# A change to a kernel

A Trainium2 kernel in raw Bass. Each change is traced through the code before it is run; then its result is given, and at the end why.

## The inputs

From the reference program:

~~~python
D_MODEL = 2048
BATCH = 1
SEQ = 256
DEPTH = 1
MEM_LEN = 256
HEAD_DIM = 128
DIFF_HEADS = 8
DIFF_HALF = HEAD_DIM // 2
DIFF_WIDTH = DIFF_HEADS * HEAD_DIM
MOBA_HEADS = 8
MOBA_WIDTH = MOBA_HEADS * HEAD_DIM
D_MIX = DIFF_WIDTH + MOBA_WIDTH
IN_COLS = 3 * DIFF_WIDTH + 3 * MOBA_WIDTH + D_MIX
MOBA_BLOCK = 256
MOBA_TOPK = 3
MOBA_Q_CHUNK = 32
DENSE_Q_BLOCK = 128
MEM_HEADS = 4
MEM_WIDTH = MEM_HEADS * HEAD_DIM
EPS = 1e-6
SPLITS = [DIFF_WIDTH, 2 * DIFF_WIDTH, 3 * DIFF_WIDTH,
          3 * DIFF_WIDTH + MOBA_WIDTH, 3 * DIFF_WIDTH + 2 * MOBA_WIDTH,
          3 * DIFF_WIDTH + 3 * MOBA_WIDTH]
kernel_name = "hybrid_diffattn_moba_gated_memxattn"
_drawn_inputs = setup_inputs
def setup_inputs(seed: int = 0) -> dict:
    key = jax.random.key(seed)
    ks = jax.random.split(key, 16)
    f32 = jnp.float32
    def w(k, shape, fan_in):
        return jax.random.normal(k, shape, f32) * fan_in ** -0.5
    def gain(k, shape):
        return 1.0 + 0.02 * jax.random.normal(k, shape, f32)
    return {
        "x": jax.random.normal(ks[0], (BATCH, SEQ, D_MODEL), f32),
        "mem": jax.random.normal(ks[1], (BATCH, MEM_LEN, D_MODEL), f32),
        "norm_mix_g": gain(ks[2], (DEPTH, D_MODEL)),
        "w_in": w(ks[3], (DEPTH, D_MODEL, IN_COLS), D_MODEL),
        "lambda_q1": 0.1 * jax.random.normal(ks[4], (DEPTH, DIFF_HALF), f32),
        "lambda_k1": 0.1 * jax.random.normal(ks[5], (DEPTH, DIFF_HALF), f32),
        "lambda_q2": 0.1 * jax.random.normal(ks[6], (DEPTH, DIFF_HALF), f32),
        "lambda_k2": 0.1 * jax.random.normal(ks[7], (DEPTH, DIFF_HALF), f32),
        "subln_g": gain(ks[8], (DEPTH, HEAD_DIM)),
        "w_out": w(ks[9], (DEPTH, D_MIX, D_MODEL), D_MIX),
        "norm_mem_g": gain(ks[10], (DEPTH, D_MODEL)),
        "mem_norm_g": gain(ks[11], (DEPTH, D_MODEL)),
        "w_q_mem": w(ks[12], (DEPTH, D_MODEL, MEM_WIDTH), D_MODEL),
        "w_kv_mem": w(ks[13], (DEPTH, D_MODEL, 2 * MEM_WIDTH), D_MODEL),
        "w_o_mem": w(ks[14], (DEPTH, MEM_WIDTH, D_MODEL), MEM_WIDTH),
        "final_g": gain(ks[15], (D_MODEL,)),
    }
def setup_inputs(seed=0):
    import zlib
    import numpy as np
    out = dict(_drawn_inputs(seed))
    spreads = {}
    factors = {'norm_mix_g': 4.109,
     'lambda_k1': 5.593,
     'lambda_q2': 5.852,
     'subln_g': 8.0,
     'norm_mem_g': 8.0,
     'mem_norm_g': 8.0,
     'final_g': 2.744}
    for name, (base, spread) in spreads.items():
        noise = np.random.default_rng([zlib.crc32(name.encode()), seed]).standard_normal(out[name].shape)
        drawn = base * np.exp(spread * noise) if base else spread * noise
        out[name] = __import__('jax').numpy.asarray(drawn.astype(out[name].dtype))
    for name, factor in factors.items():
        out[name] = (out[name] * factor).astype(out[name].dtype)
    return out
~~~

## The kernel

This version passes the check below. Parts that the changes do not touch are left out, as marked.

~~~python
from contextlib import ExitStack
import concourse.bass as bass
from concourse import mybir
F32 = mybir.dt.float32
F32R = mybir.dt.float32r
I32 = mybir.dt.int32
ACT = mybir.ActivationFunctionType
ALU = mybir.AluOpType
AX = mybir.AxisListType
P = 128
SEQ = 256
DM = 2048
NT = SEQ // P
KO = DM // P
COLS = 512
GK = 4
NG = KO // GK
HEADS = 8
PAIRS = 2 * HEADS // 2
KIND_PAIRS = HEADS // 2
HALF_D = P // 2
PAIR_HALVES = 4 * NG
SPLITS = 4
RAW = 8
EPS = 1e-6
LAM_INIT = 0.2
MASKED = -3.0e38
DIFF_SCALE = float(HALF_D) ** -0.5
HEAD_SCALE = float(P) ** -0.5
RSQRT_SEED = float(0x5F3759DF)
RSQRT_STEPS = 10
class Kind:
    def __init__(self, name, maps, scale, first_pair):
        self.name, self.maps, self.scale, self.first_pair = name, maps, scale, first_pair
        self.diff = maps == 2
DIFF = Kind("diff", 2, DIFF_SCALE, 0)
MOBA = Kind("moba", 1, HEAD_SCALE, KIND_PAIRS)
TAIL = ([("out", 0, g) for g in range(3)] + [("out", 1, g) for g in range(3)]
# ... lines 39 to 42 left out
WO_HALF0 = 2 * len(TAIL)
TAIL_GROUP0 = PAIRS * 2 * NG
TAIL_HALF0 = 2 * TAIL_GROUP0
STREAM = [(what, n, g, hf) for what, n, g in TAIL for hf in range(2)] + [
    ("wo", n, 0, hf) for n in range(4) for hf in range(2)]
BLOCKS = ([("x", 0, 4), ("x", 1, 6), ("x", 2, 4), ("x", 3, 6)]
          + [("mem", 0, 4), ("mem", 1, 6), ("x1", 0, 4), ("mem", 2, 6), ("mem", 3, 4),
             ("x1", 1, 4), ("x1", 2, 4), ("x1", 3, 4)])
BLOCK_AFTER = {5: 4, 6: 5, 8: 6, 9: 7, 10: 8, 11: 9, 14: 10, 19: 11}
WO_PIECES = (((0, 512, 2), (512, 512, 3), (1024, 512, 4), (1536, 512, 5)),
             ((0, 512, 0), (512, 512, 1), (1024, 512, 6), (1536, 256, 7), (1792, 256, 2)))
X_PARTS = ((0, 256), (256, 512), (512, 1024), (1024, 1536), (1536, 2048))
WARM_UP = (5, 4, 2)
def done_at(what, n, g):
    return TAIL_HALF0 + 2 * (TAIL.index((what, n, g)) + 1)
def wait(engine, semaphore, value):
    if isinstance(value, int) and value <= 0:
        return
    engine.wait_ge(semaphore, value)
def program(nc, x, mem, norm_mix_g, w_in, lambda_q1, lambda_k1, lambda_q2, lambda_k2,
            subln_g, w_out, norm_mem_g, mem_norm_g, w_q_mem, w_kv_mem, w_o_mem, final_g, out):
    with ExitStack() as ctx:
        def sbuf(name, shape, dtype=F32):
            return ctx.enter_context(nc.sbuf_tensor(name, shape, dtype))
        def sem(name):
            return ctx.enter_context(nc.semaphore(name))
# ... lines 69 to 78 left out
        mems = sbuf("mems", [P, NT, DM])
# ... lines 80 to 83 left out
        probT = sbuf("probT", [P, 2, 3, P])
# ... lines 85 to 87 left out
        ident = sbuf("ident", [P, P])
# ... lines 89 to 96 left out
        final_gs = w_raw[:, 0:2].rearrange("p h k n -> p (h k n)")
        def carve(tensor, start, *shape):
            size = 1
            for s in shape:
                size *= s
            flat = tensor[:, start:start + size]
            if len(shape) == 1:
                return flat, start + size
            names = "abcd"[:len(shape)]
            view = flat.rearrange(f"p ({' '.join(names)}) -> p {' '.join(names)}",
                                  **{n: s for n, s in zip(names, shape)})
            return view, start + size
        qk_sum, at = carve(pool, 0, 4, SEQ)
        gate_sb, at = carve(pool, at, NT, 2 * P)
        sig_sb, at = carve(pool, at, NT, 2 * P)
        prob_sb, at = carve(pool, at, 2, 2, SEQ + P)
        y_sb, at = carve(pool, at, NT, 2 * P)
        junk, at = carve(pool, at, COLS)
        assert at <= 9 * COLS
        r_rows = y_sb[:, :, 0:P]
        junk_row, _ = carve(pool, 0, DM)
        lam_in, _ = carve(pool, DM, 4, HALF_D)
        lam_prod, _ = carve(pool, DM + 4 * HALF_D, 2, HALF_D)
        qm_sb, at = carve(pool, 0, NT, COLS)
        km_sb, at = carve(pool, at, NT, COLS)
        vm_sb = km_sb
        qmT_sb, at = carve(pool, at, 4, SEQ)
        kmT_sb, at = carve(pool, at, 4, SEQ)
        assert at <= 8 * COLS
        mem_flat = mems[:, :, :].rearrange("p t d -> p (t d)")
        pm_sb, at = carve(mem_flat, 0, NT, 4, SEQ)
        pmT_sb, at = carve(mem_flat, at, NT, 2, 4, P)
        result = mems
        def columns(start, *shape):
            return carve(small, start, *shape)
        x_sq, at = columns(0, NT)
        x_ms, at = columns(at, NT)
        r_x, at = columns(at, NT)
        neg_r_x, at = columns(at, NT)
        r_q = {}
        for kind in (DIFF, MOBA):
            r_q[kind.name], at = columns(at, NT)
        newton, at = columns(at, 4)
        neg_max, at = columns(at, 2, 2, 2)
        exp_sum, at = columns(at, 2, 2, 2)
        inv_sum1, at = columns(at, 2, 2)
        mix, at = columns(at, 2, 2)
        inv_sum0, at = columns(at, 2, 2)
        inv_sq, at = columns(at, 2, 2)
        o_sq, at = columns(at, 2, 2)
        o_ms, at = columns(at, 2, 2)
        r_o, at = columns(at, 2, 2)
        y_scale, at = columns(at, 2, 2)
        lam_dot, at = columns(at, 2)
        lam_exp, at = columns(at, 2)
        neg_lam, at = columns(at, 1)
        mem_sq4, at = columns(at, NT, 4)
        mem_sq, at = columns(at, NT)
        sub_gain, at = columns(at, 1)
        warm, at = columns(at, 1)
        x1_tot, at = columns(at, NT)
        x2_tot, at = columns(at, NT)
        mem_ms, at = columns(at, NT)
        r_mem, at = columns(at, NT)
        x1_sq, at = columns(at, NT, 4)
        x1_ms, at = columns(at, NT)
        r_x1, at = columns(at, NT)
        q_scale, at = columns(at, NT)
        neg_max_m, at = columns(at, NT, 4)
        sum_m, at = columns(at, NT, 4)
        inv_sum_m, at = columns(at, NT, 4)
        x2_sq, at = columns(at, NT, 5)
        x2_base, at = columns(at, NT)
        x2_ms, at = columns(at, NT)
        x2_half, at = columns(at, NT)
        r_x2, at = columns(at, NT)
        assert at <= 160
        ps = ctx.enter_context(nc.psum_tensor("ps", [P, 8, COLS], F32))
        x_loaded = [sem(f"x_loaded{n}") for n in range(len(X_PARTS))]
        mem_loaded = sem("mem_loaded")
# ... lines 177 to 213 left out
        silu_steps = sem("silu_steps")
        qkT_hi_ready = sem("qkT_hi_ready")
        qkT_ready = sem("qkT_ready")
        scores_made = sem("scores_made")
        logits_ready = sem("logits_ready")
        max_ready = sem("max_ready")
        exp_ready = sem("exp_ready")
        mix_steps = sem("mix_steps")
        attn_ready = sem("attn_ready")
        probT_made = sem("probT_made")
        probT_ready = sem("probT_ready")
        pv_made = sem("pv_made")
        o_summed = sem("o_summed")
        y_steps = {"diff": sem("y_steps_diff"), "moba": sem("y_steps_moba")}
        y_ready = sem("y_ready")
        yT_made = sem("yT_made")
        yT_hi_ready = sem("yT_hi_ready")
        yT_ready = sem("yT_ready")
        mem_summed = sem("mem_summed")
# ... lines 233 to 269 left out
        x_tiles = x[0].rearrange("(t p) d -> p t d", p=P)
        mem_tiles = mem[0].rearrange("(t p) d -> p t d", p=P)
        out_tiles = out[0].rearrange("(t p) d -> p t d", p=P)
        block = ctx.enter_context(nc.Block())
        @block.sync
        def _(sp):
            SLABS = {("diff", 0): (0, 1), ("diff", 1): (2, 6), ("moba", 0): (3, 4), ("moba", 1): (5, 7)}
            def load_pair_half(kind, pair, local, n):
                wait(sp, lo_made, PAIR_HALVES * pair + n - RAW + 1)
                for part, slab in enumerate(SLABS[kind.name, n // (2 * NG)]):
                    sp.dma_start(w_raw[:, n % RAW, :, part * 2 * P:(part + 1) * 2 * P],
                                 in_slabs[n % (2 * NG)][:, :, slab, bass.ds(2 * P * local, 2 * P)]
                                 ).then_inc(half_loaded[n % RAW], 16)
            def load_x(n):
                a, b = X_PARTS[n]
                sp.dma_start(xs[:, :, a:b], x_tiles[:, :, a:b]).then_inc(x_loaded[n], 16)
            load_x(0)
            for n in range(PAIR_HALVES):
                load_pair_half(DIFF, 0, 0, n)
                if n in (0, 1, 3, 5):
                    load_x((n + 1) // 2 + 1)
                if n == 5:
                    for row, vec in ((0, norm_mem_g), (KO, mem_norm_g)):
                        sp.dma_start(gains[row:row + KO, :], vec[0].rearrange("(k p) -> k p", p=P)
                                     ).then_inc(gains_loaded, 16)
                    sp.dma_start(gains[2 * KO:2 * KO + 1, :], subln_g).then_inc(gains_loaded, 16)
                if n == 6:
                    for i, vec in enumerate((lambda_q1, lambda_k1, lambda_q2, lambda_k2)):
                        sp.dma_start(lam_in[:, i], vec[0].partition_broadcast(P)).then_inc(lam_loaded, 16)
            with sp.Fori(1, KIND_PAIRS) as j:
                for n in range(PAIR_HALVES):
                    load_pair_half(DIFF, j, j, n)
            with sp.Fori(KIND_PAIRS, PAIRS) as j:
                for n in range(PAIR_HALVES):
                    load_pair_half(MOBA, j, j - KIND_PAIRS, n)
            sp.dma_start(mems[:, :, :], mem_tiles).then_inc(mem_loaded, 16)
            for i, (what, n, g, hf) in enumerate(STREAM):
                first_col = n * COLS + (COLS if what == "vm" else 0)
                sp.wait_ge(lo_made, TAIL_HALF0 + i - RAW + 1)
                for k in range(GK // 2):
                    sp.dma_start(w_raw[:, i % RAW, k], tail_groups[what][2 * g + hf][:, k, first_col:first_col + COLS]
                                 ).then_inc(half_loaded[i % RAW], 16)
            sp.wait_ge(lo_made, TAIL_HALF0 + WO_HALF0 + 2)
            sp.dma_start(final_gs, final_g.partition_broadcast(P)).then_inc(final_g_loaded, 16)
            sp.wait_ge(out_ready[0], 1)
            sp.dma_start(out_tiles[:, 0, :], result[:, 0, :]).then_inc(out_stored, 16)
            for i, (q, engine) in enumerate(((0, 0), (2, 1), (1, 0), (3, 1))):
                sp.wait_ge(out_ready[engine], (2, 1, 3, 2)[i])
                cols = slice(q * COLS, (q + 1) * COLS)
                sp.dma_start(out_tiles[:, 1, cols], result[:, 1, cols]).then_inc(out_stored, 16)
            sp.wait_ge(out_stored, 16 * 5)
        CONSTS = 2 + 2 * HEADS
        @block.gpsimd
        def _(pool_e):
            pool_e.memset(ident[:, :], 0.0).then_inc(ident_ready, 1)
            pool_e.memset(warm, 0.0).then_inc(warm_ready, 1)
            pool_e.iota(dist[:, :], pattern=[[1, SEQ]], base=-P, channel_multiplier=-1,
                        allow_small_or_imprecise_dtypes=True).then_inc(consts_ready, 1)
            pool_e.wait_ge(ident_ready, 1)
            pool_e.affine_select(out=ident[:, :], in_=ident[:, :], compare_op=ALU.not_equal, fill=1.0,
                                 base=0, pattern=[[-1, P]], channel_multiplier=1).then_inc(ident_ready, 1)
            pool_e.wait_ge(consts_ready, 1)
            pool_e.affine_select(out=dist[:, :], in_=dist[:, :], compare_op=ALU.is_ge, fill=MASKED,
                                 base=P, pattern=[[-1, SEQ]], channel_multiplier=1).then_inc(consts_ready, 1)
            for h in range(HEADS):
                for kind in range(2):
                    pool_e.memset(slopes[:, kind * HEADS + h:kind * HEADS + h + 1],
                                  2.0 ** (-8.0 * (h + 1) / HEADS)).then_inc(consts_ready, 1)
            def alibi_pair(j):
                wait(pool_e, max_ready, 2 * j)
                for u in range(2):
                    slope = slopes[:, bass.ds(2 * j + u, 1)].to_broadcast([P, SEQ])
                    pool_e.tensor_tensor(alibi[:, u], dist[:, :], slope, ALU.mult).then_inc(alibi_ready, 1)
            pool_e.wait_ge(consts_ready, CONSTS)
            alibi_pair(0)
            with pool_e.Fori(1, PAIRS) as j:
                alibi_pair(j)
        @block.tensor
        def _(pe):
            def half_group(half, slot, banks, hi, lo, k0, first, last):
                first_half = isinstance(half, int) and half == 0
                if first_half:
                    pe.wait_ge(first_lo, 1)
                else:
                    wait(pe, lo_made, half + 1)
                for k in range(GK // 2):
                    if first_half and k == 1:
                        pe.wait_ge(lo_made, 1)
                    for t in range(NT):
                        tok = slice(t * P, (t + 1) * P)
                        acc = ps[:, banks[t], :]
                        pe.matmul(acc, hi[:, k0 + k, tok], w_hi[:, slot, k], start=first and k == 0, stop=False)
                        pe.matmul(acc, hi[:, k0 + k, tok], w_lo[:, slot, k], start=False, stop=False)
                        m = pe.matmul(acc, lo[:, k0 + k, tok], w_hi[:, slot, k], start=False,
                                      stop=last and k == GK // 2 - 1)
                m.then_inc(half_done, 1)
            def keep_busy(count):
                with pe.Fori(0, count):
                    pe.matmul(ps[:, 2, 0:P], ident[:, :], ident[:, :], start=True, stop=True)
            def transpose_block(b):
                source, n, bank = BLOCKS[b]
                rows_of = {"x": xs, "mem": mems, "x1": xs}[source]
                before = [c for c in range(b) if BLOCKS[c][2] == bank]
                if source == "x" and n > 0:
                    pe.wait_ge(x_loaded[n + 1], 16)
                if source == "mem":
                    pe.wait_ge(mem_loaded, 16)
                if source == "x1":
                    pe.wait_ge(x1_ready, NT * (n + 1))
                if before:
                    pe.wait_ge(block_lo, 2 * (before[-1] + 1))
                for i in range(2):
                    if source == "x" and n == 0:
                        pe.wait_ge(x_loaded[i], 16)
                    for k in range(2):
                        for t in range(NT):
                            col = n * COLS + (2 * i + k) * P
                            m = pe.transpose(ps[:, bank + i, (k * NT + t) * P:(k * NT + t + 1) * P],
                                             rows_of[:, t, col:col + P], ident[:, :])
                    m.then_inc(block_made, 1)
                    if source == "x" and n == 0:
                        keep_busy(WARM_UP[1 + i])
            def project_qk(half, slot, k0, first, last):
# ... lines 393 to 397 left out
                for k in range(GK // 2):
# ... lines 399 to 408 left out
                    for c in range(4):
                        m = pe.matmul(ps[:, c, 0:SEQ], w_lo[:, slot, k, c * P:(c + 1) * P], aT_hi[:, k0 + k, :],
                                      start=False, stop=last and k == GK // 2 - 1)
                m.then_inc(half_done, 1)
            def attend_scores(n, a, kind):
                if n == 10:
                    pe.wait_ge(qkT_ready, 2 * a + 2)
                    for u in range(2):
                        parts = [slice(c * HALF_D, (c + 1) * HALF_D) if kind.diff else slice(0, P)
                                 for c in range(kind.maps)]
                        for lhs, rhs, first, last in ((qT_hi, 0, True, False), (qT_hi, 1, False, False),
                                                      (qT_lo, 0, False, True)):
                            for c, part in enumerate(parts):
                                pe.matmul(ps[:, 2 * u + c, 0:SEQ], lhs[part, u, P:SEQ], kT_parts[part, u, rhs],
                                          start=first, stop=last)
                        for c, part in enumerate(parts):
                            pe.matmul(ps[:, 2 * u + c, SEQ:2 * SEQ], qT_hi[part, u, 0:P],
                                      kT_parts[part, u, :, 0:P], start=True, stop=False)
                        for c, part in enumerate(parts):
                            m = pe.matmul(ps[:, 2 * u + c, SEQ + P:2 * SEQ], qT_lo[part, u, 0:P],
                                          kT_parts[part, u, 0, 0:P], start=False, stop=True)
                        m.then_inc(scores_made, 1)
                if n == 15:
                    wait(pe, yT_ready, a)
                    for u in range(2):
                        pe.wait_ge(attn_ready if kind.diff else exp_ready, 2 * a + u + 1)
                        for i, col in enumerate((SEQ, 0, P)):
                            m = pe.transpose(ps[:, 6 + u, i * P:(i + 1) * P], prob_sb[:, u, 0, col:col + P],
                                             ident[:, :])
                        m.then_inc(probT_made, 1)
            def attend_values(n, a):
                if n == 2:
                    pe.wait_ge(v_ready, 2 * a + 2)
                    for u in range(2):
                        pe.wait_ge(probT_ready, 2 * a + u + 1)
                        head = slice(u * P, (u + 1) * P)
                        for t, i, kt in ((0, 0, 0), (1, 1, 0), (1, 2, 1)):
                            m = pe.matmul(ps[:, 6 + u, t * P:(t + 1) * P], probT[:, u, i], v_sb[:, kt, head],
                                          start=kt == 0, stop=kt == t)
                        m.then_inc(pv_made, 1)
                if n == 7:
                    pe.wait_ge(y_ready, a + 1)
                    for u in range(2):
                        for t in range(NT):
                            m = pe.transpose(ps[:, 6, (u * NT + t) * P:(u * NT + t + 1) * P],
                                             y_sb[:, t, u * P:(u + 1) * P], ident[:, :])
                    m.then_inc(yT_made, 1)
            def pair_window(j, kind, first=False):
                for n in range(PAIR_HALVES):
                    within = n % (2 * NG)
# ... lines 459 to 464 left out
                    if n < PAIR_HALVES // 2:
                        if first:
                            pe.wait_ge(block_lo, n + 1)
                        project_qk(PAIR_HALVES * j + n, n % SPLITS, within * (GK // 2), within == 0,
                                   within == 2 * NG - 1)
                    else:
                        half_group(PAIR_HALVES * j + n, n % SPLITS, (4, 5), aT_hi, aT_lo, within * (GK // 2),
                                   within == 0, within == 2 * NG - 1)
# ... lines 473 to 489 left out
            pe.wait_ge(mix_gain_loaded, 16)
            pe.transpose(ps[:, 3, 0:KO], mix_gain[:, :], ident[0:KO, 0:KO]).then_inc(gainsT_made, 1)
            transpose_block(0)
            pair_window(0, DIFF, True)
# ... lines 494 to 501 left out
            for w, (what, n, g) in enumerate(TAIL):
                if (what, n, g) == ("out", 0, 0):
                    pe.wait_ge(max_ready, 2 * PAIRS)
                if (what, n, g) == ("out", 2, 0):
                    pe.wait_ge(x1_ready, NT * 1)
                if (what, n, g) == ("out", 3, 0):
                    pe.wait_ge(x1_ready, NT * 2)
                if what == "km" and g == 0:
                    pe.wait_ge(x1_ready, NT * 3)
                if what == "vm" and g == 0:
                    pe.wait_ge(x1_ready, NT * 4)
                if what == "qm":
                    b = BLOCKS.index(("x1", g, 4))
                    pe.wait_ge(block_lo, 2 * (max(b, BLOCKS.index(("mem", 2, 6))) + 1))
                hi, lo = operand[what]
                for hf in range(2):
                    if (what, n, g, hf) == ("out", 0, 3, 1):
                        pe.wait_ge(yT_ready, PAIRS)
                    k0 = (g * GK if what in ("out", "km", "vm") else 0) + hf * (GK // 2)
                    half_group(TAIL_HALF0 + 2 * w + hf, (2 * w + hf) % SPLITS, banks_of[what, n], hi, lo, k0,
                               g == 0 and hf == 0, g == NG - 1 and hf == 1)
                    if 2 * w + hf <= 7:
                        attend_values(2 * w + hf, PAIRS - 1)
                if w in BLOCK_AFTER:
                    transpose_block(BLOCK_AFTER[w])
                if (what, n, g) == ("km", 0, 2):
                    pe.wait_ge(qm_ready, NT)
                    for h in range(4):
                        for t in range(NT):
                            m = pe.transpose(ps[:, 4 + h // 2, ((h % 2) * NT + t) * P:((h % 2) * NT + t + 1) * P],
                                             qm_sb[:, t, h * P:(h + 1) * P], ident[:, :])
                        if h % 2:
                            m.then_inc(qmT_made, 1)
                if (what, n, g) == ("vm", 0, 0):
                    pe.wait_ge(km_ready, NT)
                    for h in range(4):
                        for t in range(NT):
                            m = pe.transpose(ps[:, 6 + h // 2, ((h % 2) * NT + t) * P:((h % 2) * NT + t + 1) * P],
                                             km_sb[:, t, h * P:(h + 1) * P], ident[:, :])
                        if h % 2:
                            m.then_inc(kmT_made, 1)
# ... lines 543 to 558 left out
            def memory_output(t):
                pe.wait_ge(pmT_ready[0], t + 1)
                pe.wait_ge(pmT_ready[1], t + 1)
                for h in range(4):
                    head = slice(h * P, (h + 1) * P)
                    for kb in range(2):
                        m = pe.matmul(ps[:, t, head], vm_sb[:, kb, head], pmT_sb[:, t, kb, h],
                                      start=kb == 0, stop=kb == 1)
                m.then_inc(omT_made, 1)
# ... lines 568 to 576 left out
                def split_rows(h):
                    half = 2 * (col // COLS) + h // 2
                    cols = slice(col % COLS, col % COLS + width)
                    if half < SPLITS:
                        return wo_hi[:, half, h % 2, cols], wo_lo[:, half, h % 2, cols]
                    return w_hi[:, half % SPLITS, h % 2, cols], w_lo[:, half % SPLITS, h % 2, cols]
# ... lines 583 to 601 left out
        def _(act):
            def split_hi(half, i, turn, tail=False):
                act.wait_ge(half_loaded[i % RAW], 32 * (turn + i // RAW + 1))
                raw = w_raw[:, i % RAW]
                if tail and i in range(WO_HALF0, WO_HALF0 + SPLITS):
                    act.activation(wo_hi[:, i - WO_HALF0], raw, ACT.Copy).then_inc(hi_made, 1)
                    return
                behind = 2 * SPLITS if tail and i >= WO_HALF0 else SPLITS
                wait(act, half_done, half - behind + 1)
                if isinstance(half, int) and half == 0:
                    act.activation(w_hi[:, 0, 0], raw[:, 0], ACT.Copy).then_inc(first_hi, 1)
                    act.activation(w_hi[:, 0, 1], raw[:, 1], ACT.Copy).then_inc(hi_made, 1)
                    return
                act.activation(w_hi[:, i % SPLITS], raw, ACT.Copy).then_inc(hi_made, 1)
            def block_hi_bank(b, i):
                source, n, bank = BLOCKS[b]
                first_gain = {"x": 0, "x1": KO, "mem": 2 * KO}[source]
                act.wait_ge(block_made, 2 * b + i + 1)
                for k in (2 * i, 2 * i + 1):
                    into = cT_hi[:, k] if source == "x1" else aT_hi[:, GK * n + k]
                    gain = first_gain + GK * n + k
                    m = act.activation(into, ps[:, bank + i, (k % 2) * SEQ:(k % 2 + 1) * SEQ], ACT.Identity,
                                       scale=gainsT[:, gain:gain + 1])
                m.then_inc(block_hi, 1)
            def chunk_b_out(a, t):
                gate = ps[:, 4 + t, 2 * P:4 * P]
                act.activation(sig_sb[:, t], gate, ACT.Exp, scale=neg_r_x[:, t:t + 1])
                act.activation(gate_sb[:, t], gate, ACT.Identity, scale=r_x[:, t:t + 1]).then_inc(gate_ready, 1)
                act.activation(v_sb[:, t], ps[:, 4 + t, 0:2 * P], ACT.Identity, scale=r_x[:, t:t + 1]
                               ).then_inc(v_ready, 1)
            def attend_scores(n, a, kind):
                if n == 8:
                    act.wait_ge(half_done, PAIR_HALVES * a + PAIR_HALVES // 2)
                    wait(act, qkT_ready, 2 * a)
                    act.activation(qk_sum, ps[:, 0:4, SEQ:2 * SEQ], ACT.Copy).then_inc(qk_side_ready, 1)
                if n == 9:
                    act.wait_ge(q_summed, a + 1)
                    act.activation(qT_hi[:, :, :], qk_sum[:, 0:2], ACT.Copy).then_inc(qkT_hi_ready, 1)
                    act.wait_ge(k_summed, a + 1)
                    act.activation(kT_parts[:, :, 0, :], qk_sum[:, 2:4], ACT.Copy).then_inc(qkT_hi_ready, 1)
                if n in (12, 13):
                    u = n - 12
                    act.wait_ge(max_ready, 2 * a + u + 1)
                    for c in range(kind.maps):
                        for t in (1, 0):
                            cols = slice(0, SEQ) if t == 1 else slice(SEQ, SEQ + P)
                            m = act.activation(prob_sb[:, u, c, cols], prob_sb[:, u, c, cols], ACT.Exp,
                                               bias=neg_max[:, u, t, c:c + 1],
                                               accum_out=exp_sum[:, c, u, t:t + 1])
                    m.then_inc(exp_ready, 1)
            def attend_values(n, a, kind):
                if n == 0:
                    act.wait_ge(half_done, PAIR_HALVES * (a + 1))
                    chunk_b_out(a, 0)
                    for u in range(2):
                        act.wait_ge(probT_made, 2 * a + u + 1)
                        act.activation(probT[:, u].rearrange("p i q -> p (i q)"), ps[:, 6 + u, 0:3 * P], ACT.Copy
                                       ).then_inc(probT_ready, 1)
                if n == 1:
                    chunk_b_out(a, 1)
                if n == 4 and kind.diff:
                    for u in range(2):
                        act.wait_ge(pv_made, 2 * a + u + 1)
                        for t in range(NT):
                            m = act.activation(junk[:, (2 * u + t) * P:(2 * u + t + 1) * P],
                                               ps[:, 6 + u, t * P:(t + 1) * P],
                                               ACT.Square, accum_out=o_sq[:, u, t:t + 1])
                        m.then_inc(o_summed, 1)
                if n == 10:
                    gain = sub_gain[:, 0:1] if kind.diff else 1.0
                    act.wait_ge(yT_made, a + 1)
                    act.activation(yT_hi[:, bass.ds(2 * a, 2), :], ps[:, 6, :].rearrange("p (u s) -> p u s", s=SEQ),
                                   ACT.Identity, scale=gain).then_inc(yT_hi_ready, 1)
            def pair_window(j, before, kind):
                for n in range(PAIR_HALVES):
                    split_hi(PAIR_HALVES * j + n + 2, n + 2, 2 * j)
                    attend_values(n, j - 1, before)
                    attend_scores(n, j, kind)
            act.dma_start(mix_gain[:, :], norm_mix_g[0].rearrange("(k p) -> k p", p=P)).then_inc(mix_gain_loaded, 16)
# ... lines 681 to 706 left out
            act.wait_ge(r_x_ready, 1)
            with act.Fori(1, KIND_PAIRS) as j:
                pair_window(j, DIFF, DIFF)
            pair_window(KIND_PAIRS, DIFF, MOBA)
            with act.Fori(KIND_PAIRS + 1, PAIRS) as j:
                pair_window(j, MOBA, MOBA)
            block_half = {2 * w + 2: b for w, b in BLOCK_AFTER.items()}
            for i in range(2 * len(TAIL)):
                split_hi(TAIL_HALF0 + i + 2, i + 2, 2 * PAIRS, True)
                if i <= 11:
                    attend_values(i, PAIRS - 1, MOBA)
                if i in block_half:
                    block_hi_bank(block_half[i], 0)
                if i - 1 in block_half:
                    block_hi_bank(block_half[i - 1], 1)
                if i in (17, 19, 27, 39):
                    n = {17: 0, 19: 1, 27: 2, 39: 3}[i]
                    act.wait_ge(x1_ready, NT * (n + 1))
                    for t in range(NT):
# ... lines 726 to 729 left out
                if i in range(28, 36):
                    t, q = (i - 28) // 4, i % 4
                    if i == 28:
                        act.wait_ge(mem_loaded, 16)
                    act.activation(junk[:, :], mems[:, t, q * COLS:(q + 1) * COLS], ACT.Square,
                                   accum_out=mem_sq4[:, t, q:q + 1]).then_inc(mem_summed, 1)
                    act.wait_ge(mem_summed, i - 27)
# ... lines 737 to 794 left out
        def _(dve):
            def split_lo(half, i, tail=False):
                over_yT = tail and i in range(WO_HALF0, WO_HALF0 + SPLITS)
                hi = wo_hi[:, i - WO_HALF0] if over_yT else w_hi[:, i % SPLITS]
                lo = wo_lo[:, i - WO_HALF0] if over_yT else w_lo[:, i % SPLITS]
                if isinstance(half, int) and half == 0:
                    dve.wait_ge(first_hi, 1)
                    dve.tensor_tensor(lo[:, 0], w_raw[:, 0, 0], hi[:, 0].bitcast(F32), ALU.subtract
                                      ).then_inc(first_lo, 1)
                    dve.wait_ge(hi_made, 1)
                    dve.tensor_tensor(lo[:, 1], w_raw[:, 0, 1], hi[:, 1].bitcast(F32), ALU.subtract
                                      ).then_inc(lo_made, 1)
                    return
                dve.wait_ge(hi_made, half + 1)
                dve.tensor_tensor(lo, w_raw[:, i % RAW], hi.bitcast(F32), ALU.subtract).then_inc(lo_made, 1)
            def block_lo_bank(b, i):
                source, n, bank = BLOCKS[b]
                first_gain = {"x": 0, "x1": KO, "mem": 2 * KO}[source]
                dve.wait_ge(block_hi, 2 * b + i + 1)
                for k in (2 * i, 2 * i + 1):
                    hi, lo = (cT_hi[:, k], cT_lo[:, k]) if source == "x1" else \
                             (aT_hi[:, GK * n + k], aT_lo[:, GK * n + k])
                    gain = first_gain + GK * n + k
                    m = dve.scalar_tensor_tensor(lo, ps[:, bank + i, (k % 2) * SEQ:(k % 2 + 1) * SEQ],
                                                 gainsT[:, gain:gain + 1], hi.bitcast(F32),
                                                 ALU.mult, ALU.subtract)
                m.then_inc(block_lo, 1)
            def rsqrt(y, a, scratch, steps, done):
                dve.tensor_scalar(y.bitcast(I32), a.bitcast(I32), -0.5, RSQRT_SEED, ALU.mult, ALU.add
                                  ).then_inc(steps, 1)
                for i in range(3):
                    dve.wait_ge(steps, done + 3 * i + 1)
                    dve.scalar_tensor_tensor(scratch, a, -0.5, y, ALU.mult, ALU.mult).then_inc(steps, 1)
                    dve.wait_ge(steps, done + 3 * i + 2)
                    dve.tensor_tensor(scratch, scratch, y, ALU.mult).then_inc(steps, 1)
                    dve.wait_ge(steps, done + 3 * i + 3)
                    dve.scalar_tensor_tensor(y, scratch, 1.5, y, ALU.add, ALU.mult).then_inc(steps, 1)
                dve.wait_ge(steps, done + RSQRT_STEPS)
            def silu_piece(a, i):
                t, half = i // 2, slice((i % 2) * P, (i % 2 + 1) * P)
                dve.wait_ge(gate_ready, 2 * a + t + 1)
                s, gate = sig_sb[:, t, half], gate_sb[:, t, half]
                dve.tensor_scalar(s, s, 1.0, None, ALU.add).then_inc(silu_steps, 1)
                dve.wait_ge(silu_steps, 12 * a + 3 * i + 1)
                dve.reciprocal(s, s).then_inc(silu_steps, 1)
                dve.wait_ge(silu_steps, 12 * a + 3 * i + 2)
                dve.tensor_tensor(gate, gate, s, ALU.mult).then_inc(silu_steps, 1)
            def attend_scores(n, a, kind):
# ... lines 843 to 857 left out
                if n in (11, 12):
# ... lines 859 to 871 left out
                    for i, (t, cols) in enumerate(((1, slice(0, SEQ)), (0, slice(SEQ, SEQ + P)))):
                        dve.wait_ge(logits_ready, 6 * a + 3 * u + i + 2)
                        m = dve.tensor_reduce(neg_max[:, u, t, 0:kind.maps], prob_sb[:, u, 0:kind.maps, cols],
                                              axis=AX.X, op=ALU.max, negate=True)
                    m.then_inc(max_ready, 1)
                if n in (13, 14) and kind.diff:
                    u = n - 13
                    dve.wait_ge(exp_ready, 2 * a + u + 1)
                    dve.reciprocal(inv_sum1[:, u], exp_sum[:, 1, u]).then_inc(mix_steps, 1)
                    dve.wait_ge(mix_steps, 4 * local + 2 * u + 1)
# ... lines 882 to 884 left out
                    for t, cols in ((1, slice(0, SEQ)), (0, slice(SEQ, SEQ + P))):
                        m = dve.scalar_tensor_tensor(prob_sb[:, u, 0, cols], prob_sb[:, u, 1, cols],
                                                     mix[:, u, t:t + 1], prob_sb[:, u, 0, cols],
                                                     ALU.mult, ALU.add)
                    m.then_inc(attn_ready, 1)
            def attend_values(n, a, kind):
                local = a - kind.first_pair
                if n in (1, 2, 3, 4):
                    silu_piece(a, n - 1)
                if n == 5:
                    steps = y_steps[kind.name]
                    if kind.diff:
                        done = local * (5 + RSQRT_STEPS)
                        dve.wait_ge(o_summed, 2 * local + 2)
                        dve.reciprocal(inv_sum0, exp_sum[:, 0]).then_inc(steps, 1)
                        dve.wait_ge(steps, done + 1)
                        dve.tensor_tensor(inv_sq, inv_sum0, inv_sum0, ALU.mult).then_inc(steps, 1)
                        dve.wait_ge(steps, done + 2)
                        dve.scalar_tensor_tensor(o_ms, o_sq, 1.0 / P, inv_sq, ALU.mult, ALU.mult
                                                 ).then_inc(steps, 1)
                        dve.wait_ge(steps, done + 3)
                        dve.tensor_scalar(o_ms, o_ms, EPS, None, ALU.add).then_inc(steps, 1)
                        dve.wait_ge(steps, done + 4)
                        flat = "p u t -> p (u t)"
                        rsqrt(r_o.rearrange(flat), o_ms.rearrange(flat), newton, steps, done + 4)
                        dve.tensor_tensor(y_scale, r_o, inv_sum0, ALU.mult).then_inc(steps, 1)
                        dve.wait_ge(steps, done + 5 + RSQRT_STEPS)
                    else:
                        dve.reciprocal(y_scale, exp_sum[:, 0]).then_inc(steps, 1)
                        dve.wait_ge(steps, local + 1)
                if n == 6:
                    dve.wait_ge(pv_made, 2 * a + 2)
                    dve.wait_ge(silu_steps, 12 * a + 12)
                    for u in range(2):
                        for t in range(NT):
                            head = slice(u * P, (u + 1) * P)
                            m = dve.scalar_tensor_tensor(y_sb[:, t, head], ps[:, 6 + u, t * P:(t + 1) * P],
                                                         y_scale[:, u, t:t + 1], gate_sb[:, t, head],
                                                         ALU.mult, ALU.mult)
                    m.then_inc(y_ready, 1)
                if n == 10:
                    gain = sub_gain[:, 0:1] if kind.diff else 1.0
                    hi = yT_hi[:, bass.ds(2 * a, 2), :]
                    lo = yT_lo[:, bass.ds(2 * a, 2), :]
                    dve.wait_ge(yT_hi_ready, a + 1)
                    dve.scalar_tensor_tensor(lo, ps[:, 6, :].rearrange("p (u s) -> p u s", s=SEQ), gain,
                                             hi.bitcast(F32), ALU.mult, ALU.subtract).then_inc(yT_ready, 1)
            def pair_window(j, before, kind):
                for n in range(PAIR_HALVES):
                    split_lo(PAIR_HALVES * j + n + 2, n + 2)
                    attend_values(n, j - 1, before)
                    attend_scores(n, j, kind)
            def row_rms(sums, ms, r, steps, extra):
                dve.tensor_scalar(ms, sums, 1.0 / DM, EPS, ALU.mult, ALU.add).then_inc(steps, 1)
                dve.wait_ge(steps, extra + 1)
                rsqrt(r, ms, newton[:, 0:NT], steps, extra + 1)
# ... lines 941 to 988 left out
                attend_scores(n, 0, DIFF)
            with dve.Fori(1, KIND_PAIRS) as j:
                pair_window(j, DIFF, DIFF)
            pair_window(KIND_PAIRS, DIFF, MOBA)
            with dve.Fori(KIND_PAIRS + 1, PAIRS) as j:
                pair_window(j, MOBA, MOBA)
            block_half = {2 * w + 2: b for w, b in BLOCK_AFTER.items()}
            for i in range(2 * len(TAIL)):
                split_lo(TAIL_HALF0 + i + 2, i + 2, True)
                if i <= 10:
                    attend_values(i, PAIRS - 1, MOBA)
                if i in block_half:
                    block_lo_bank(block_half[i], 0)
                if i - 1 in block_half:
                    block_lo_bank(block_half[i - 1], 1)
                if i in (14, 16, 26, 38):
                    n = {14: 0, 16: 1, 26: 2, 38: 3}[i]
                    dve.wait_ge(half_done, done_at("out", n, 3))
                    for t in range(NT):
# ... lines 1008 to 1069 left out
            for t in range(NT):
# ... lines 1071 to 1097 left out
                for i in range(3):
# ... lines 1099 to 1101 left out
                    dve.scalar_tensor_tensor(y, s, 1.5, y, ALU.add, ALU.mult
                                             ).then_inc(r_x2_steps if i < 2 else r_x2_ready, 1)
                dve.wait_ge(r_x2_ready, t + 1)
                dve.wait_ge(x2_gained, pieces)
# ... lines 1106 to 1108 left out
_INS = ["x", "mem", "norm_mix_g", "w_in", "lambda_q1", "lambda_k1", "lambda_q2", "lambda_k2",
        "subln_g", "w_out", "norm_mem_g", "mem_norm_g", "w_q_mem", "w_kv_mem", "w_o_mem", "final_g"]
def kernel(**inputs):
# ... lines 1112 to 1116 left out
    for name in _INS:
        a = np.ascontiguousarray(inputs[name])
        arrays[f"in_{name}"] = a
        args.append(nc.dram_tensor(f"in_{name}", a.shape, mybir.dt.from_np(a.dtype), kind="ExternalInput").ap())
    out = nc.dram_tensor("out", (1, SEQ, DM), F32, kind="ExternalOutput").ap()
# ... lines 1122 to 1125 left out
~~~

## The check

Each version is built for the chip and then run in the instruction-level simulator with its race detector on. The run must end, and the outputs must be finite and agree with the reference within bounds. A version can fail by a data race, a semaphore race, a deadlock, NaN or inf, wrong values, a read of memory that it has not written, or a refusal by the build. The simulator fills memory that was never written with NaN and refuses most reads of bytes that still belong to an earlier tile.

## Change 1, to the kernel above

~~~diff
--- before.py
+++ after.py
@@ -4,6 +4,7 @@
 F32 = mybir.dt.float32
 F32R = mybir.dt.float32r
 I32 = mybir.dt.int32
+U16 = mybir.dt.uint16
 ACT = mybir.ActivationFunctionType
 ALU = mybir.AluOpType
 AX = mybir.AxisListType
@@ -53,6 +54,8 @@
              ((0, 512, 0), (512, 512, 1), (1024, 512, 6), (1536, 256, 7), (1792, 256, 2)))
 X_PARTS = ((0, 256), (256, 512), (512, 1024), (1024, 1536), (1536, 2048))
 WARM_UP = (5, 4, 2)
+TURN_AT = (9, 10)
+MEM_LOAD_AT = 13
 def done_at(what, n, g):
     return TAIL_HALF0 + 2 * (TAIL.index((what, n, g)) + 1)
 def wait(engine, semaphore, value):
@@ -127,6 +130,10 @@
         pm_sb, at = carve(mem_flat, 0, NT, 4, SEQ)
         pmT_sb, at = carve(mem_flat, at, NT, 2, 4, P)
         result = mems
+        prob_planes, at = carve(mem_flat, 0, 2, SEQ + P)
+        prob_planes = prob_planes.bitcast(U16)
+        probT_planes, at = carve(mem_flat, at, 2, SEQ + P)
+        probT_planes = probT_planes.bitcast(U16)
         def columns(start, *shape):
             return carve(small, start, *shape)
         x_sq, at = columns(0, NT)
@@ -220,7 +227,8 @@
         exp_ready = sem("exp_ready")
         mix_steps = sem("mix_steps")
         attn_ready = sem("attn_ready")
-        probT_made = sem("probT_made")
+        planes_ready = sem("planes_ready")
+        planes_turned = sem("planes_turned")
         probT_ready = sem("probT_ready")
         pv_made = sem("pv_made")
         o_summed = sem("o_summed")
@@ -283,6 +291,11 @@
             def load_x(n):
                 a, b = X_PARTS[n]
                 sp.dma_start(xs[:, :, a:b], x_tiles[:, :, a:b]).then_inc(x_loaded[n], 16)
+            def turn_probabilities(a, u):
+                sp.wait_ge(planes_ready, 2 * a + u + 1)
+                sp.nop(nofuse=True)
+                sp.dma_start_transpose(probT_planes[:, u].rearrange("p (i q) -> p i q", q=P), prob_planes[:, u]
+                                       ).then_inc(planes_turned, 16)
             load_x(0)
             for n in range(PAIR_HALVES):
                 load_pair_half(DIFF, 0, 0, n)
@@ -299,16 +312,24 @@
             with sp.Fori(1, KIND_PAIRS) as j:
                 for n in range(PAIR_HALVES):
                     load_pair_half(DIFF, j, j, n)
+                    if n in TURN_AT:
+                        turn_probabilities(j - 1, n - TURN_AT[0])
             with sp.Fori(KIND_PAIRS, PAIRS) as j:
                 for n in range(PAIR_HALVES):
                     load_pair_half(MOBA, j, j - KIND_PAIRS, n)
-            sp.dma_start(mems[:, :, :], mem_tiles).then_inc(mem_loaded, 16)
+                    if n in TURN_AT:
+                        turn_probabilities(j - 1, n - TURN_AT[0])
             for i, (what, n, g, hf) in enumerate(STREAM):
                 first_col = n * COLS + (COLS if what == "vm" else 0)
                 sp.wait_ge(lo_made, TAIL_HALF0 + i - RAW + 1)
                 for k in range(GK // 2):
                     sp.dma_start(w_raw[:, i % RAW, k], tail_groups[what][2 * g + hf][:, k, first_col:first_col + COLS]
                                  ).then_inc(half_loaded[i % RAW], 16)
+                if i in TURN_AT:
+                    turn_probabilities(PAIRS - 1, i - TURN_AT[0])
+                if i == MEM_LOAD_AT:
+                    sp.wait_ge(probT_ready, 2 * PAIRS)
+                    sp.dma_start(mems[:, :, :], mem_tiles).then_inc(mem_loaded, 16)
             sp.wait_ge(lo_made, TAIL_HALF0 + WO_HALF0 + 2)
             sp.dma_start(final_gs, final_g.partition_broadcast(P)).then_inc(final_g_loaded, 16)
             sp.wait_ge(out_ready[0], 1)
@@ -340,10 +361,19 @@
                 for u in range(2):
                     slope = slopes[:, bass.ds(2 * j + u, 1)].to_broadcast([P, SEQ])
                     pool_e.tensor_tensor(alibi[:, u], dist[:, :], slope, ALU.mult).then_inc(alibi_ready, 1)
+            def merge_probabilities(a):
+                for u in range(2):
+                    pool_e.wait_ge(planes_turned, 32 * a + 16 * (u + 1))
+                    pool_e.nop(nofuse=True)
+                    pool_e.tensor_copy(probT[:, u].rearrange("p i q -> p (i q)").bitcast(U16)
+                                       .rearrange("p (c h) -> p h c", h=2),
+                                       probT_planes[:, u].rearrange("p (h c) -> p h c", h=2)).then_inc(probT_ready, 1)
             pool_e.wait_ge(consts_ready, CONSTS)
             alibi_pair(0)
             with pool_e.Fori(1, PAIRS) as j:
                 alibi_pair(j)
+                merge_probabilities(j - 1)
+            merge_probabilities(PAIRS - 1)
         @block.tensor
         def _(pe):
             def half_group(half, slot, banks, hi, lo, k0, first, last):
@@ -428,25 +458,18 @@
                             m = pe.matmul(ps[:, 2 * u + c, SEQ + P:2 * SEQ], qT_lo[part, u, 0:P],
                                           kT_parts[part, u, 0, 0:P], start=False, stop=True)
                         m.then_inc(scores_made, 1)
-                if n == 15:
+            def attend_values(n, a):
+                if n == 4:
                     wait(pe, yT_ready, a)
-                    for u in range(2):
-                        pe.wait_ge(attn_ready if kind.diff else exp_ready, 2 * a + u + 1)
-                        for i, col in enumerate((SEQ, 0, P)):
-                            m = pe.transpose(ps[:, 6 + u, i * P:(i + 1) * P], prob_sb[:, u, 0, col:col + P],
-                                             ident[:, :])
-                        m.then_inc(probT_made, 1)
-            def attend_values(n, a):
-                if n == 2:
                     pe.wait_ge(v_ready, 2 * a + 2)
                     for u in range(2):
                         pe.wait_ge(probT_ready, 2 * a + u + 1)
                         head = slice(u * P, (u + 1) * P)
-                        for t, i, kt in ((0, 0, 0), (1, 1, 0), (1, 2, 1)):
+                        for t, i, kt in ((0, 2, 0), (1, 0, 0), (1, 1, 1)):
                             m = pe.matmul(ps[:, 6 + u, t * P:(t + 1) * P], probT[:, u, i], v_sb[:, kt, head],
                                           start=kt == 0, stop=kt == t)
                         m.then_inc(pv_made, 1)
-                if n == 7:
+                if n == 9:
                     pe.wait_ge(y_ready, a + 1)
                     for u in range(2):
                         for t in range(NT):
@@ -520,7 +543,7 @@
                     k0 = (g * GK if what in ("out", "km", "vm") else 0) + hf * (GK // 2)
                     half_group(TAIL_HALF0 + 2 * w + hf, (2 * w + hf) % SPLITS, banks_of[what, n], hi, lo, k0,
                                g == 0 and hf == 0, g == NG - 1 and hf == 1)
-                    if 2 * w + hf <= 7:
+                    if 2 * w + hf <= 9:
                         attend_values(2 * w + hf, PAIRS - 1)
                 if w in BLOCK_AFTER:
                     transpose_block(BLOCK_AFTER[w])
@@ -649,17 +672,22 @@
                                                bias=neg_max[:, u, t, c:c + 1],
                                                accum_out=exp_sum[:, c, u, t:t + 1])
                     m.then_inc(exp_ready, 1)
+                if n in (14, 15):
+                    u = n - 14
+                    if kind.diff:
+                        act.wait_ge(attn_ready, 2 * (a - kind.first_pair) + u + 1)
+                    else:
+                        act.wait_ge(exp_ready, 2 * a + u + 1)
+                    act.activation(prob_planes[:, u].rearrange("p (h c) -> p h c", h=2),
+                                   prob_sb[:, u, 0, :].bitcast(U16).rearrange("p (c h) -> p h c", h=2), ACT.Copy
+                                   ).then_inc(planes_ready, 1)
             def attend_values(n, a, kind):
                 if n == 0:
                     act.wait_ge(half_done, PAIR_HALVES * (a + 1))
                     chunk_b_out(a, 0)
-                    for u in range(2):
-                        act.wait_ge(probT_made, 2 * a + u + 1)
-                        act.activation(probT[:, u].rearrange("p i q -> p (i q)"), ps[:, 6 + u, 0:3 * P], ACT.Copy
-                                       ).then_inc(probT_ready, 1)
                 if n == 1:
                     chunk_b_out(a, 1)
-                if n == 4 and kind.diff:
+                if n == 6 and kind.diff:
                     for u in range(2):
                         act.wait_ge(pv_made, 2 * a + u + 1)
                         for t in range(NT):
@@ -667,7 +695,7 @@
                                                ps[:, 6 + u, t * P:(t + 1) * P],
                                                ACT.Square, accum_out=o_sq[:, u, t:t + 1])
                         m.then_inc(o_summed, 1)
-                if n == 10:
+                if n == 12:
                     gain = sub_gain[:, 0:1] if kind.diff else 1.0
                     act.wait_ge(yT_made, a + 1)
                     act.activation(yT_hi[:, bass.ds(2 * a, 2), :], ps[:, 6, :].rearrange("p (u s) -> p u s", s=SEQ),
@@ -713,7 +741,7 @@
             block_half = {2 * w + 2: b for w, b in BLOCK_AFTER.items()}
             for i in range(2 * len(TAIL)):
                 split_hi(TAIL_HALF0 + i + 2, i + 2, 2 * PAIRS, True)
-                if i <= 11:
+                if i <= 12:
                     attend_values(i, PAIRS - 1, MOBA)
                 if i in block_half:
                     block_hi_bank(block_half[i], 0)
@@ -891,7 +919,7 @@
                 local = a - kind.first_pair
                 if n in (1, 2, 3, 4):
                     silu_piece(a, n - 1)
-                if n == 5:
+                if n == 7:
                     steps = y_steps[kind.name]
                     if kind.diff:
                         done = local * (5 + RSQRT_STEPS)
@@ -912,7 +940,7 @@
                     else:
                         dve.reciprocal(y_scale, exp_sum[:, 0]).then_inc(steps, 1)
                         dve.wait_ge(steps, local + 1)
-                if n == 6:
+                if n == 8:
                     dve.wait_ge(pv_made, 2 * a + 2)
                     dve.wait_ge(silu_steps, 12 * a + 12)
                     for u in range(2):
@@ -922,7 +950,7 @@
                                                          y_scale[:, u, t:t + 1], gate_sb[:, t, head],
                                                          ALU.mult, ALU.mult)
                     m.then_inc(y_ready, 1)
-                if n == 10:
+                if n == 12:
                     gain = sub_gain[:, 0:1] if kind.diff else 1.0
                     hi = yT_hi[:, bass.ds(2 * a, 2), :]
                     lo = yT_lo[:, bass.ds(2 * a, 2), :]
@@ -995,7 +1023,7 @@
             block_half = {2 * w + 2: b for w, b in BLOCK_AFTER.items()}
             for i in range(2 * len(TAIL)):
                 split_lo(TAIL_HALF0 + i + 2, i + 2, True)
-                if i <= 10:
+                if i <= 12:
                     attend_values(i, PAIRS - 1, MOBA)
                 if i in block_half:
                     block_lo_bank(block_half[i], 0)
~~~

### Trace

1. The hunks, in order.
 - Constants: `U16`, `TURN_AT = (9, 10)`, `MEM_LOAD_AT = 13`.
 - Carves: `prob_planes` and `probT_planes` over the start of `mems`.
 - Semaphores: `planes_ready` and `planes_turned` replace `probT_made`.
 - SP: `turn_probabilities`, called at n = 9 and 10 of later windows and of the tail stream; the `mems` load moves to tail index 13 behind `probT_ready`.
 - Pool: `merge_probabilities` writes `probT` and increments `probT_ready`.
 - PE: the n == 15 transposes into banks 6 and 7 go; values move from 2 to 4 with new block indices, and y transposes move from 7 to 9.
 - ACT: plane split at 14 and 15; PSUM copies to `probT` removed; squares 4 to 6, yT 10 to 12, tail limit 12.
 - DVE: 5 to 7, 6 to 8, 10 to 12, tail limit 12.

2. Space and shapes. Each carve is [128, 2, 384] fp32, 768 words, so `mems` words 0..1535 of 4096 are used with no growth. The U16 bitcast gives [128, 2, 768]. ACT writes both h = 0 and h = 1 over 384 columns, covering all 768 elements of `prob_planes[:, u]`. The DMA fills 6 x 128 = 768 of `probT_planes[:, u]`. No unwritten byte is read.

3. Is the arithmetic right? The low halves occupy plane columns 0..383 and the high halves 384..767. After transposition, block i of 0..2 is the low plane of source columns 128i, and 3..5 the high plane. The Pool copy puts h back beside c, restoring fp32 words. A uint16 passes through fp32 exactly, being below 2^24. Source block 0 is t = 1, kt = 0; block 1 is t = 1, kt = 1; block 2 is columns 256..383, t = 0. The list `((0, 2, 0), (1, 0, 0), (1, 1, 1))` agrees.

4. Operand legality. The transpose is issued from SP, its dtype is 2 bytes, it has 128 partitions, and it writes SBUF. The Trainium skill's DMA page requires HWDGE, 2-byte data, SBUF output and a partition count that is a multiple of 16, among other things. Both u slices start at multiples of 1536 bytes within the tensor. Pool touches SBUF only. Both transposes use one stream, so the crossbar warning about two streams does not apply.

5. Can SP block itself? For window j it waits at n = 9 for `planes_ready` 2(j-1)+1, which ACT gives at n = 14 of window j-1, after split half 16j. Load 16j+9 requires `lo_made` 16j+2, already past that point. Load 16j+10 requires 16j+3, split by DVE at n = 0 of window j. PE waits for `probT_ready` only at n = 4. No cycle for j = 1, 4 or 7.

6. Can Pool block alibi? `alibi_pair(j)` comes before `merge_probabilities(j - 1)`, so scores of pair j have their input. The next alibi needs `max_ready` 2j+2, later than the merge. No cycle.

7. Tail progress. Load 13 needs `lo_made` TAIL_HALF0+6, and `probT_ready` 16 is reached before PE's step 4. The first mem block follows w = 5, half 11, after values at 4 and y at 9. ACT at i = 12 needs `half_done` TAIL_HALF0+11, met by half 10. PE's explicit `wait_ge(yT_ready, PAIRS)` sits at `("out", 0, 3, 1)`; its index falls in left-out lines, but DVE's use at i = 14 fits half 13, before bank 6 is reused by mem block 1. No failure is shown.

8. Are the moved buffers overwritten early? ACT writes planes for pair a at n = 14, after its n = 12 wait on `yT_made` for pair a-1. That follows PE values, which follow `probT_ready`, which follows Pool's read and its wait on the turns. So `prob_planes`, `probT_planes` and `probT` are each released, provided the waits on `planes_turned` mean what they count. `prob_sb` is read by ACT at 14 and 15; DVE rewrites it in the next window at 11 behind later `hi_made` values from the same FIFO engine. Closed.

9. The `mems` load against the planes: `sp.wait_ge(probT_ready, 2 * PAIRS)` comes after all 16 merges, each after its transpose. No overlap, again given the turn counts.

10. What does each count on `planes_turned` mean? Both u values do `.then_inc(planes_turned, 16)`, and Pool does `pool_e.wait_ge(planes_turned, 32 * a + 16 * (u + 1))`. For a = 0 the waits are 16 then 32; for a = 3, 112 then 128; for a = 7, 240 then 256. At 32a+32 both DMAs of the pair have landed, so the second wait is sound. At 32a+16 the question is whether DMA u = 1 can already be in flight.

11. Test of that question. SP issues u = 0 at n = 9, then `load_pair_half` at n = 10 waits on `lo_made`, then waits `planes_ready` 2a+2, then issues u = 1. `planes_ready` 2a+2 is ACT's n = 15 plane copy, which waits `attn_ready` or `exp_ready`, never `planes_turned`. `lo_made` 16j+3 also does not depend on the turn. `sp.nop(nofuse=True)` waits for no DMA. Hence nothing makes SP wait for u = 0 to complete, and both can be outstanding.

12. Consequence. The Trainium skill's DMA page states that engines of one DMA finish independently, and that two in-flight DMAs sharing a semaphore let a wait on the first multiple be filled by the second's increments; the same queue does not order completion. So 32a+16 can be met by a mixture of both turns, with Pool then reading `probT_planes[:, 0]` before all of it has landed. In the other printed SP transfers, `half_loaded` is awaited at the full 32 per slot turn and each x part owns a semaphore, so they do not close this one.

13. Ranking. Arithmetic, space and progress hold on the printed lines. The fault is the partial wait on `planes_turned`, first met at pair 0, u = 0; the unordered read of `probT_planes` is its result rather than a separate missing wait. Remaining doubt is whether the detector orders same-queue completions. The forecast is a semaphore race.

Verdict before the run: it fails with a semaphore race (chance of passing: 27 in 100).

### Result

The version failed with a semaphore race.

~~~text
SemaphoreRace: Pool (I-838) waits for semaphore $160 planes_turned >= 16, which can be met by SP (I-247) (incremented it to 16) and also by SP (I-265) (incremented it to 32): on hardware the wait may pass after either.
~~~

## Trying a fix

Steps 10 to 12 of the trace found this fault: Pool I-838 is the pair 0, u = 0 wait for `planes_turned` >= 16, SP I-247 the turn it wants, and SP I-265 the u = 1 turn raising the shared count to 32. Each u needs its own semaphore.

~~~diff
--- before.py
+++ after.py
@@ -229,5 +229,5 @@
         attn_ready = sem("attn_ready")
         planes_ready = sem("planes_ready")
-        planes_turned = sem("planes_turned")
+        planes_turned = [sem(f"planes_turned{u}") for u in range(2)]
         probT_ready = sem("probT_ready")
         pv_made = sem("pv_made")
@@ -296,5 +296,5 @@
                 sp.nop(nofuse=True)
                 sp.dma_start_transpose(probT_planes[:, u].rearrange("p (i q) -> p i q", q=P), prob_planes[:, u]
-                                       ).then_inc(planes_turned, 16)
+                                       ).then_inc(planes_turned[u], 16)
             load_x(0)
             for n in range(PAIR_HALVES):
@@ -364,5 +364,5 @@
             def merge_probabilities(a):
                 for u in range(2):
-                    pool_e.wait_ge(planes_turned, 32 * a + 16 * (u + 1))
+                    pool_e.wait_ge(planes_turned[u], 16 * (a + 1))
                     pool_e.nop(nofuse=True)
                     pool_e.tensor_copy(probT[:, u].rearrange("p i q -> p (i q)").bitcast(U16)
~~~

Each semaphore gets 16 per pair, so Pool waits for 16 * (a + 1). The next turn of the same u follows `planes_ready` from ACT, which follows `yT_made`, PE's values, `probT_ready` and hence Pool's wait, so it cannot fill that wait. One more semaphore is used. The remaining risk is a fault hidden behind the first one, in the transpose's layout, the uint16 copies or left-out lines; the printed lines show none. Chance of passing: 80 in 100.

The patched version passed the check.

The pass bears out the cause: with one semaphore per u, no other turn can meet Pool's wait, and the printed lines order the next turn of that u after it. The patch cures the fault and adds no wait: both turns may still be in flight together. A semaphore for each u is not the only cure: had SP waited for the u = 0 turn to complete before it issued u = 1, the shared count would have been safe too, but the two turns could no longer overlap. It costs one more semaphore and gives up no part of the change. No other printed wait needs the same mending. The patched version was not run on a chip.

## Why change 1 failed

The deciding rule comes from the Trainium skill's DMA page: each DMA's engines finish independently, so with two in flight on one semaphore the first multiple of 16 can be filled partly by the second. Before the change no DMA stood on this path: PE and ACT, each in order, raised `probT_made` and `probT_ready`. A chip could be harmed too: Pool could copy `probT_planes[:, 0]` while part of it is stale (not run).

The trace in hindsight. The forecast was right, by the right cause. Steps 10 to 12 decided it, and they hold, as do the recounted waits (16 and 32 for a = 0, 112 and 128 for a = 3, 240 and 256 for a = 7). Step 7 rested partly on left-out TAIL lines and said so. The doubt in step 13, whether the detector orders same-queue completions, is settled: it did not accept queue order here. The pass of the patched version agrees, for the simulator, with what steps 2 to 9 say of arithmetic, operands and progress; it does not settle the chip. No second fault showed.

To carry over. When a change makes successive DMAs increment one semaphore and a consumer waits for a partial total, check whether the later DMA's increment is ordered after that wait, or after the increments that the wait counts, as when the issuer first waits for the earlier DMA to complete. If it is ordered after neither, queue order does not make the count identify the earlier DMA.
